# A change to a kernel

A Trainium2 kernel in Tile. Each change is traced through the code before it is run; then its result is given, and at the end why.

## The inputs

From the reference program:

~~~python
D_MODEL = 2048
BATCH = 1
SEQ = 256
DEPTH = 2
HEAD_DIM = 128
ROPE_THETA = 10000.0
BLOCK_Q = 128
EPS = 1e-6
NEG_INF = -1e30
A_HEADS = 8
A_KV_HEADS = 2
IDX_HEADS = 16
IDX_DIM = 128
IDX_TOPK = 256
CONV_CH = 1024
CONV_WIDTH = 31
C_HEADS = 8
N_BRANCH = 3
A_WIDTH = A_HEADS * HEAD_DIM
A_KV_WIDTH = A_KV_HEADS * HEAD_DIM
C_WIDTH = C_HEADS * HEAD_DIM
SPLITS = (A_WIDTH, A_KV_WIDTH, A_KV_WIDTH, A_WIDTH,
          IDX_HEADS * IDX_DIM, IDX_DIM, IDX_HEADS,
          2 * CONV_CH, CONV_CH,
          C_WIDTH, C_WIDTH, C_WIDTH, C_WIDTH,
          N_BRANCH * D_MODEL)
IN_WIDTH = sum(SPLITS)
kernel_name = "hybrid_dsa_conformer_stickbreak_block"
_drawn_inputs = setup_inputs
def setup_inputs(seed: int = 0) -> dict:
    key = jax.random.key(seed)
    ks = jax.random.split(key, 14)
    f32 = jnp.float32
    nrm = lambda k, shape, scale: jax.random.normal(k, shape, f32) * scale
    return {
        "x": nrm(ks[0], (BATCH, SEQ, D_MODEL), 1.0),
        "norm_w": 1.0 + nrm(ks[1], (DEPTH, D_MODEL), 0.02),
        "w_in": nrm(ks[2], (DEPTH, D_MODEL, IN_WIDTH), D_MODEL ** -0.5),
        "conv_w": nrm(ks[3], (DEPTH, CONV_WIDTH, 1, CONV_CH), CONV_WIDTH ** -0.5),
        "conv_b": nrm(ks[4], (DEPTH, CONV_CH), 0.01),
        "conv_ln_w": 1.0 + nrm(ks[5], (DEPTH, CONV_CH), 0.02),
        "conv_ln_b": nrm(ks[6], (DEPTH, CONV_CH), 0.01),
        "w_a_out": nrm(ks[7], (DEPTH, A_WIDTH, D_MODEL), A_WIDTH ** -0.5),
        "w_b_out": nrm(ks[8], (DEPTH, CONV_CH, D_MODEL), CONV_CH ** -0.5),
        "w_c_out": nrm(ks[9], (DEPTH, C_WIDTH, D_MODEL), C_WIDTH ** -0.5),
        "w_out": nrm(ks[10], (DEPTH, D_MODEL, D_MODEL), (2.0 * D_MODEL) ** -0.5),
        "final_norm_w": 1.0 + nrm(ks[11], (D_MODEL,), 0.02),
    }
def setup_inputs(seed=0):
    import zlib
    import numpy as np
    out = dict(_drawn_inputs(seed))
    spreads = {}
    factors = {'norm_w': 4.499, 'conv_b': 8.0, 'conv_ln_w': 8.0, 'conv_ln_b': 8.0, 'final_norm_w': 2.91}
    for name, (base, spread) in spreads.items():
        noise = np.random.default_rng([zlib.crc32(name.encode()), seed]).standard_normal(out[name].shape)
        drawn = base * np.exp(spread * noise) if base else spread * noise
        out[name] = __import__('jax').numpy.asarray(drawn.astype(out[name].dtype))
    for name, factor in factors.items():
        out[name] = (out[name] * factor).astype(out[name].dtype)
    return out
~~~

## The kernel

This version passes the check below. Parts that the changes do not touch are left out, as marked.

~~~python
from contextlib import ExitStack, nullcontext
from functools import partial
import concourse.bass as bass
import concourse.tile as tile
from concourse import mybir
from concourse._compat import with_exitstack
F32 = mybir.dt.float32
F32R = mybir.dt.float32r
U16 = mybir.dt.uint16
AF = mybir.ActivationFunctionType
ALU = mybir.AluOpType
AX = mybir.AxisListType
P = 128
S = 256
NT = S // P
D = 2048
KD = D // P
CW = 1024
KC = CW // P
DEPTH = 2
NH = 8
NIH = 16
TOPK = 64
TAPS = 31
PRE = 2
URGENT = 10 ** 6
EPS = 1e-6
NEG = -1e30
TAKEN = -3e38
RATES = (1.2, 1.1, 2.1)
LEAD = 4
TURN = (8, 8)
EARLY = (4, 6)
LATE = (6, 6)
MERGED = ((3, 7), (3, 6), (3, 5))
FAST = ((0, 0), (0, 1))
SCALE = float(128 ** -0.5)
WI_SCALE = float(16 ** -0.5 * 128 ** -0.5)
O_QA, O_KA, O_VA, O_ZA = 0, 1024, 1280, 1536
O_QI, O_KI, O_WI = 2560, 4608, 4736
O_UA, O_UG, O_ZB = 4752, 5776, 6800
O_QC, O_KC, O_VC, O_ZC, O_G = 7824, 8848, 9872, 10896, 11920
P_CW, P_CB, P_LW, P_LB, P_END = 0, 248, 256, 264, 272
C_NW, C_X, C_ID, C_ONE, C_CB, C_SM, C_UP, C_COS, C_SIN, C_PR = (
    0, 32, 544, 672, 800, 1056, 1184, 1312, 1568, 1824)
C_END = C_PR + DEPTH * P_END
@with_exitstack
def trunk(ctx: ExitStack, tc: tile.TileContext, x, xt, w_in, w_a, w_b, w_c, w_out,
          fnw, consts, out):
    nc = tc.nc
    cp = ctx.enter_context(tc.tile_pool(name="consts", bufs=1))
    wp = ctx.enter_context(tc.tile_pool(name="weights", bufs=1))
    sp = ctx.enter_context(tc.tile_pool(name="slots", bufs=1))
    tp = ctx.enter_context(tc.tile_pool(name="temps", bufs=1))
    dp = ctx.enter_context(tc.tile_pool(name="scratch", bufs=1, space=bass.MemoryType.DRAM))
    ap = ctx.enter_context(tc.tile_pool(name="acc", bufs=2, space=bass.MemoryType.PSUM))
    mp = ctx.enter_context(tc.tile_pool(name="mm", bufs=2, space=bass.MemoryType.PSUM))
    cst = cp.tile([P, C_END], F32, name="cst")
    xin = x.rearrange("(t p) d -> p t d", p=P)
    first = [None]
    def queued():
        return tc.issue_after(first[0].ins) if first[0] is not None else nullcontext()
    idle = tp.tile([P, P], F32, tag="dg", bufs=1, name="idle")
    nc.vector.memset(idle, 0.0)
    eps = cp.tile([P, 1], F32, name="eps")
# ... lines 66 to 69 left out
    upper_r, ones_r = (cp.tile([P, P], F32R, name=n) for n in ("upper_r", "ones_r"))
    def heads(a, n):
        return a.unsqueeze(1).to_broadcast([a.shape[0], n, a.shape[-1]])
# ... lines 73 to 78 left out
    def nm(s):
        uid[0] += 1
        return f"{s}_{uid[0]}"
    def slot(dt=F32):
        return sp.tile([P, KC, S], dt, tag="s8", bufs=12, name=nm("s8"))
    def big():
        return [slot(), slot()]
    def at(b, k):
        return b[k // KC][:, k % KC, :]
    def parts(n, own=()):
        own = list(own)
        return own + [slot(F32R).rearrange("p (k w) t -> p k w t", w=2) for _ in range(n // 4 - len(own))]
    def part(b, i, k, n=1, ts=slice(0, S)):
        return b[k // 4][:, k % 4:k % 4 + n, i, ts]
    def hi(b, k, n=1, ts=slice(0, S)):
        return part(b, 0, k, n, ts)
    def lo(b, k, n=1, ts=slice(0, S)):
        return part(b, 1, k, n, ts)
    def split_at(b, k, n, src, ts=slice(0, S)):
        split(hi(b, k, n, ts), lo(b, k, n, ts), src)
    def mm_tile():
        return mp.tile([P, 1024], F32, tag="mm", name=nm("mm"))
    def acc_tile():
        return ap.tile([P, 2, 512], F32, tag="acc", name=nm("acc"))
    def t4(dt=F32):
        return tp.tile([P, 1024], dt, tag="t4", bufs=8, name=nm("t4"))
    def ev():
        return tp.tile([P, 512], F32, tag="ev", bufs=3, name=nm("ev"))
    def small(w=16, bufs=8):
        return tp.tile([P, w], F32, tag=f"sm{w}", bufs=bufs, name=nm("sm"))
    waiting = []
    count = [0]
    stages = []
    def advance(e):
        try:
            e[1] = count[0] + next(e[0])
        except StopIteration:
            (stages if e in stages else turns).remove(e)
    turns = []
    def background(mm):
        for es in (turns, stages[:2]):
            due = sorted((e for e in es if e[1] <= count[0]), key=lambda e: e[1])
            for e in due[:pace[0]]:
                with tc.issue_after(mm.ins), tc.issue_after(lows[0].ins), tc.issue_after(highs[0].ins):
                    advance(e)
    def settle():
        while turns:
            advance(turns[0])
    def words(slots):
        if slots:
            both = sp.tile([P, 4096], U16, tag="s8", bufs=12, name=nm("s8"))
            return both[:, :2048], both[:, 2048:]
        return tuple(tp.tile([P, 2048], U16, tag="t4", bufs=8, name=nm("t4")) for _ in range(2))
    def turn_in(src, dst, then=None, slots=True, turn=TURN, early=False):
        own, cols = words(slots)
        rows = own.rearrange("p (t w d) -> p t w d", t=NT, w=2)
        s16 = src.bitcast(U16).rearrange("p t (d w) -> p t d w", w=2)
        with tc.high_priority():
            for i in range(2):
                nc.scalar.copy(rows[:, :, i, :], s16[:, :, :, i])
        def steps():
            yield turn[0]
            with tc.high_priority() if turn in MERGED else nullcontext():
                for t in range(NT):
                    nc.sync.dma_start(cols.rearrange("p (g t) -> p g t", g=8)[:, :, t * P:(t + 1) * P],
                                      own[:, t * 1024:(t + 1) * 1024], transpose=True)
            yield turn[1]
            halves_ = cols.rearrange("p (w f t) -> p w f t", w=2, f=4)
            into = own.bitcast(F32).rearrange("p (f t) -> p f t", f=4) if dst is None else dst
            d16 = into.bitcast(U16).rearrange("p f (t w) -> p f t w", w=2)
            bound = turn == LATE or turn in MERGED
            with tc.issue_after(lows[0].ins) if bound else nullcontext(), tc.high_priority() if bound else nullcontext():
                nc.vector.tensor_copy(d16[:, :, :, 1], halves_[:, 1])
            with tc.issue_after(highs[0].ins) if bound else nullcontext(), tc.high_priority() if bound else nullcontext():
                (nc.vector.tensor_copy if early else nc.scalar.copy)(d16[:, :, :, 0], halves_[:, 0])
            more = None
            if dst is None:
                more = then(into, cols.bitcast(F32).rearrange("p (f t) -> p f t", f=4))
            elif then is not None:
                more = then()
            if hasattr(more, "send"):
                yield from more
        turns.append([steps(), count[0] + 0])
        advance(turns[-1])
    def start(gen):
        stages.append([gen, 0])
        return stages[-1]
    def finish():
        while stages:
            advance(stages[0])
    hold = [False]
    pace = [1]
    sums = []
    def add_taps():
        while sums:
            sums.pop(0)()
    def drain(after):
        with tc.issue_after(after.ins):
            add_taps()
        if hold[0]:
            return
        if waiting and waiting[0][0] <= 0:
            with tc.issue_after(highs[0].ins):
                for f in waiting.pop(0)[1]:
                    f()
        for it in waiting:
            it[0] -= 1
    def flush():
        while waiting:
            for f in waiting.pop(0)[1]:
                f()
            add_taps()
        add_taps()
# ... lines 192 to 194 left out
    highs = [None]
    def paced(dst, src):
        mark, copy = small(3, 12), small(5, 4)
        with tc.high_priority():
            nc.scalar.copy(mark, landed[0][:, 0, 0:3])
        seen = nc.gpsimd.tensor_copy(copy[:, :3], mark)
        with tc.issue_after(seen.ins):
            nc.gpsimd.dma_start(dst, src)
    def operands(shape):
        return tuple(wp.tile(shape, F32R, tag=t, bufs=3, name=nm(t)) for t in ("wh", "wl"))
    def load_unit(w, k0, kn, segs, dst=None):
        n = sum(c for _, c in segs)
        raw = wp.tile([P, kn, n], F32, tag="raw", bufs=6, name=nm("raw"))
# ... lines 208 to 227 left out
    def high(u):
        with tc.high_priority():
            highs[0] = nc.scalar.copy(u[1], u[0])
        landed[0] = u[1].bitcast(F32)
    def low(u):
        with tc.high_priority():
            sub = nc.vector.tensor_sub(u[2], u[0], u[1].bitcast(F32))
        lows[0] = sub
        drain(sub)
    def unit(*args, **kw):
        u = load_unit(*args, **kw)
        high(u)
        low(u)
        return u[1:]
    def mult(o, lhsT, rhs, start, stop):
        newest[0] = nc.tensor.matmul(o, lhsT, rhs, start=start, stop=stop, skip_group_check=True)
        return newest[0]
    def chunk_T(w, c0, n, act, nk, t0=0):
        acc = acc_tile()
        nf = n // P
        nt = S - t0
        ku = min(8, 1024 // n)
        for k0 in range(0, nk, ku):
            wh, wl = unit(w, k0, ku, [(c0, n)])
            for k in range(ku):
                both = act[(k0 + k) // 4][:, (k0 + k) % 4, :, t0:]
                for f in range(nf):
                    mult(acc[:, f, :2 * nt].rearrange("p (w t) -> p w t", w=2), wh[:, k, f * P:(f + 1) * P],
                         both, k0 + k == 0, False)
            for k in range(ku):
                for f in range(nf):
                    mm = mult(acc[:, f, :nt], wl[:, k, f * P:(f + 1) * P], hi(act, k0 + k)[:, 0, t0:],
                              False, k0 + k == nk - 1)
            background(mm)
        return acc[:, :nf, :2 * nt]
    def total(acc, dst):
        with tc.high_priority():
            nt = acc.shape[2] // 2
            nc.scalar.copy(dst, acc[:, :, nt:])
            nc.vector.tensor_add(dst, acc[:, :, :nt], dst)
    def summed(acc):
        nf = acc.shape[1]
        v = ev()[:, :nf * acc.shape[2] // 2]
        v3 = v.rearrange("p (f t) -> p f t", f=nf)
        total(acc, v3)
        return v, v3
# ... lines 274 to 289 left out
    def token_products(accs, n, w_, act, k0, ku, nk, ts):
        for i, j in ((0, 0), (1, 0), (0, 1)):
            for t, acc in zip(ts, accs):
                for k in range(ku):
                    a = part(act, i, k0 + k, 1, slice(t * P, (t + 1) * P))[:, 0, :]
                    mm = mult(acc[:, :n], a, w_[j][:, k, :], k0 + k == 0 and i == 0 and j == 0,
                              k0 + k == nk - 1 and j == 1)
        return mm
    def chunk_steps(w, segs, act, nk, ku=2, whole=False):
        acc = acc_tile()
        n = sum(c for _, c in segs)
        accs = [acc[:, t, :] for t in range(NT)]
        for k0 in range(0, nk, ku):
            background(token_products(accs, n, unit(w, k0, ku, segs), act, k0, ku, nk, range(NT)))
            yield
        return acc if whole else accs
    def chunk_W(w, c0, act):
        acc = acc_tile()
        for k0 in range(0, KD, 2):
            background(token_products([acc[:, t, :] for t in range(NT)], 512, unit(w, k0, 2, [(c0, 512)]), act, k0, 2, KD,
                                      range(NT)))
        return acc
    def chunk_N(*args, **kw):
        steps = chunk_steps(*args, **kw)
        while True:
            try:
                next(steps)
            except StopIteration as e:
                return e.value
# ... lines 319 to 333 left out
    def warm_sqrt():
        d = small(1, 2)
        tc.keep_in_program_order(nc.scalar.activation(d, eps, AF.Sqrt))
    def diag_cols(r):
        dg = tp.tile([P, S], F32, tag="dg", bufs=1, name=nm("dg"))
        with tc.high_priority(offset=URGENT):
            for t in range(NT):
                nc.vector.tensor_scalar(dg[:, t * P:(t + 1) * P], ident, r[:, t:t + 1], None, op0=ALU.mult)
        return dg
    def split(h, l, src):
        nc.scalar.copy(h, src)
        nc.vector.tensor_sub(l, src, h.bitcast(F32))
    def pair(n):
        return tuple(tp.tile([P, n], F32R, tag=t, bufs=2, name=nm(t)) for t in ("ph", "pl"))
    def rope(acc, dst, halves=None):
# ... lines 349 to 352 left out
        with tc.high_priority():
            nc.scalar.copy(sw[0:64, :], a[64:128, :])
            nc.scalar.copy(sw[64:128, :], a[0:64, :])
            s3 = sw.rearrange("p (h t) -> p h t", h=nh)
            nc.vector.tensor_mul(dst, a3, cos2[:, :nh, S - nt:])
            nc.vector.tensor_mul(s3, s3, sin2[:, :nh, S - nt:])
            nc.vector.tensor_add(dst, dst, s3)
            if halves is not None:
                halves(dst)
    def complete(e):
        while e in stages:
            advance(e)
    def gate(c0, o, b, w, hx, park=None, slots=True, turn=TURN, need=()):
        def gated(k, z, v):
            for e in need:
                complete(e)
            nc.scalar.activation(v, z, AF.Silu)
            nc.vector.tensor_mul(z, v, o[:, k:k + 4, :])
            b.extend(parts(4))
            split_at(b, k, 4, z)
            if park is not None:
                for i in range(k, k + 4, 2):
                    nc.gpsimd.dma_start(park[:, i:i + 2], part(b, slice(0, 2), i, 2))
        for k in range(0, KC, 4):
            turn_in(chunk_W(w, c0 + k * P, hx), None, partial(gated, k), slots, turn)
    def taps(yT, cv, pr, c0, q):
        d = TAPS - 1 - q
        last = d == 0
        o = cv[:, c0:c0 + 4, :] if last else t4().rearrange("p (c t) -> p c t", c=4)
        for i in range(4):
            c = c0 + i
            wq = pr[:, P_CW + c * TAPS + q:P_CW + c * TAPS + q + 1]
            if last:
                nc.scalar.activation(o[:, i, :], yT[:, c, :], AF.Identity, scale=wq,
                                     bias=pr[:, P_CB + c:P_CB + c + 1])
            else:
                nc.scalar.activation(o[:, i, :S - d], yT[:, c, :S - d], AF.Copy, scale=wq)
        if not last:
            to = cv[:, c0:c0 + 4, d:]
            sums.append(lambda: nc.vector.tensor_add(to, to, o[:, :, :S - d]))
    def x_squares(xc, ssq, q, ts, offset=URGENT):
        n = xc[0].shape[-1]
        sq = ev()
        with tc.high_priority(offset=offset):
            for xt, t in zip(xc, ts):
                nc.scalar.activation(sq[:, :n], xt, AF.Square, accum_out=ssq[:, t, q:q + 1])
    def x_turn(xc, ps=None, k0=0, k1=4):
        if ps is None:
            ps = mm_tile().rearrange("p (k t) -> p k t", t=S)
        for kk in range(k0, k1):
            for i in range(NT):
                nc.tensor.transpose(ps[:, kk, i * P:(i + 1) * P], xc[:, i, kk * P:(kk + 1) * P], ident)
        return ps
    def x_parts(ps, xn, k, nw, n):
        xT, ux = xn
        xs = xT[k // KC][:, k % KC:k % KC + n, :]
        nc.vector.tensor_mul(xs, ps, nw[:, k:k + n].unsqueeze(2).to_broadcast([P, n, S]))
        split_at(ux, k, n, xs)
    def ssq_total(ssq):
        s = small(2)[:, :ssq.shape[1]]
        with tc.high_priority(offset=URGENT):
            nc.vector.reduce_sum(s, ssq, axis=AX.X)
        return s
    x1 = dp.tile([NT, P, D], F32, name="x1")
    parked = [dp.tile([P, KC, 2, S], F32R, name=f"parked{b}") for b in range(3)]
    gates = [dp.tile([NT, P, D], F32, name=f"gates{b}") for b in range(3)]
    xn = (big(), parts(KD))
    def load_x(k):
        with tc.high_priority(offset=URGENT), queued():
            dma = nc.sync.dma_start(xn[0][k // KC][:, k % KC:k % KC + 2, :], xt[:, k:k + 2, :])
        first[0] = dma
    with tc.high_priority(offset=URGENT):
        for c0, c1 in ((0, C_X + S), (C_X + S, C_ID)):
# ... lines 426 to 429 left out
    for layer in range(DEPTH):
# ... lines 431 to 433 left out
        hx = parts(KD)
        xT, ux = xn
        rb = tp.tile([P, S], F32, tag="rb", bufs=1, name=nm("rb"))
        seg = [[(O_UG, 512)], [(O_UA, 512)]]
        with tc.manual_schedule(engines={nc.vector.engine}), ExitStack() as order:
            def x_pair(k, xT=xT, layer=layer):
                if layer == 0 and k == 0:
                    return cst[:, C_X:C_ID].rearrange("p (k t) -> p k t", k=2)
                return xT[k // KC][:, k % KC:k % KC + 2, :]
            def scale_x(i):
                k = i * 2
                xs = x_pair(k)
                if layer:
                    nc.vector.tensor_mul(xs, xs, heads(rb, 2))
                else:
                    for j in range(2):
                        nc.vector.scalar_tensor_tensor(xs[:, j, :], xs[:, j, :], nw[:, k + j:k + j + 1], rb,
                                                       op0=ALU.mult, op1=ALU.mult)
                nc.scalar.copy(hi(hx, k, 2), xs)
            def low_x(i):
                k = i * 2
                xs = x_pair(k)
                nc.vector.tensor_sub(lo(hx, k, 2), xs, hi(hx, k, 2).bitcast(F32))
            def spread(v):
                rps = mm_tile()
                with tc.high_priority(offset=URGENT), tc.issue_after(newest[0].ins):
                    nc.tensor.matmul(rps[:, :S], ones, v, start=True, stop=True)
                nc.scalar.copy(rb, rps[:, :S])
            def roots(v):
                rps = mm_tile()
                with tc.high_priority(offset=URGENT), tc.issue_after(newest[0].ins):
                    for t in range(NT):
                        nc.tensor.matmul(rps[:, t:t + 1], v[:, t * P:(t + 1) * P], ones[:, :1], start=True, stop=True)
                state["r"] = rsqrt_mean(rps[:, :NT], D)
                state["dg"] = diag_cols(state["r"])
# ... lines 469 to 486 left out
            def load(n=1):
                for _ in range(n):
                    if todo:
                        loaded.append(load_unit(w, *todo.pop(0)))
            def convert(n=1):
                for _ in range(n):
                    if loaded:
                        u = loaded.pop(0)
                        high(u)
                        low(u)
                        ready.append(u)
            def advance_units(k0):
                load()
                convert()
                return next_unit(k0), None
            def next_unit(k0):
                _, wh, wl = ready.pop(0)
                return [(k0 + k, (wh[:, k, :], wl[:, k, :])) for k in range(wh.shape[1])]
            state = {}
            def x_high(k):
                for j in range(k, k + 2):
                    nc.scalar.activation(hi(ux, j)[:, 0, :], x_pair(k)[:, j - k, :], AF.Copy, scale=nw[:, j:j + 1])
            def x_low(k):
                for j in range(k, k + 2):
                    nc.vector.scalar_tensor_tensor(lo(ux, j)[:, 0, :], x_pair(k)[:, j - k, :], nw[:, j:j + 1],
                                                   hi(ux, j)[:, 0, :].bitcast(F32), op0=ALU.mult, op1=ALU.subtract)
# ... lines 513 to 526 left out
            def step(k):
                x_high(k)
                high(loaded[0])
                x_low(k)
                for n in range(2 if k == 2 else 1):
                    if n:
                        high(loaded[0])
                    low(loaded[0])
                    ready.append(loaded.pop(0))
                for q in {4: (0,), 6: (2, 4), 8: (6,), 10: (8,), 12: (10, 12), 14: (14,)}.get(k, ()):
                    x_square(q)
# ... lines 538 to 555 left out
                    def between():
                        step(2)
                        load_x(6)
                        load()
# ... lines 560 to 572 left out
            def start_1(k0):
                if k0 == 2:
                    x_parts(x_turn(tail), xn, 12, nw, 4)
                if k0 == 14:
                    state["r"] = rsqrt_mean(ssq_total(ssq), D)
                    state["dg"] = diag_cols(state["r"])
                return advance_units(k0)
# ... lines 580 to 596 left out
        yT, cv = slot(), slot()
        for j in range(2):
# ... lines 599 to 605 left out
            else:
# ... lines 607 to 612 left out
                del g, a
            def begin(j=j, yT=yT, cv=cv, pr=pr):
                for q in reversed(range(TAPS)):
                    waiting.append([4, [partial(taps, yT, cv, pr, j * 4, q)]])
                    if q % 8 == 0:
                        waiting.append([4, []])
            turn_in(u, yT[:, j * 4:j * 4 + 4, :], begin, turn=(TURN, EARLY)[j == 0], early=True)
        qcT = slot()
# ... lines 621 to 632 left out
        def diag(b):
            return (b[:, :512].rearrange("p (h t) -> p h t", h=2)[:, :, 0:P],
                    b[:, 512:768].rearrange("p (h t) -> p h t", h=2))
        def stick(h0, qcT=qcT, kcT=kcT, vcr=vcr, diag=diag):
# ... lines 637 to 640 left out
            for q in range(2):
                nc.tensor.matmul(ps[:, 512 + q * P:512 + (q + 1) * P], kcT[:, h0 + q, P:S],
                                 qcT[:, h0 + q, P:S], start=True, stop=True)
            nk, lb = t4(), t4()
            ab = nc.scalar.activation(nk[:, :768], ps[:, :768], AF.Abs)
# ... lines 646 to 656 left out
            for d in diag(nk):
                nc.vector.tensor_mul(d, d, smask2)
            pr_ = pair(768)
            nc.scalar.copy(pr_[0], nk[:, :768])
            yield 1
            nc.vector.tensor_sub(pr_[1], nk[:, :768], pr_[0].bitcast(F32))
            yield 2
            pc = mm_tile()
            for i, v in enumerate(pr_):
                nc.tensor.matmul(pc[:, :512], upper_r, v[:, :512], start=i == 0, stop=False)
            for i, v in enumerate(pr_):
                nc.tensor.matmul(pc[:, :512].rearrange("p (h t) -> p h t", h=2)[:, :, P:S], ones_r,
                                 v[:, 512:768].rearrange("p (h t) -> p h t", h=2), start=False, stop=i == 1)
            for i, v in enumerate(pr_):
                nc.tensor.matmul(pc[:, 512:768], upper_r, v[:, 512:768], start=i == 0, stop=i == 1)
# ... lines 672 to 687 left out
        pace[0] = 2
# ... lines 689 to 692 left out
        ki = tp.tile([P, 2 * S], F32R, tag="ki", bufs=1, name=nm("ki")).rearrange("p (i c t) -> p i c t", i=2, c=1)
# ... lines 694 to 703 left out
        wf = wi[:, 0, :].rearrange("p (g q) -> p g q", q=2)
        nc.scalar.copy(wp_[0:64], wf[64:128, :, 0])
        nc.scalar.copy(wp_[64:128], wf[64:128, :, 1])
        rope(chunk_T(w, O_KA, 256, hx, KD), kaT)
        qaT = slot()
        def spin(q4):
            for h in range(0, 4, 2):
                a3 = q4[:, h:h + 2, :]
                yield 1
                s3 = ev().rearrange("p (h t) -> p h t", h=2)
                nc.scalar.copy(s3[0:64], a3[64:128])
                nc.scalar.copy(s3[64:128], a3[0:64])
                yield 1
                nc.vector.tensor_mul(a3, a3, cos2)
                nc.vector.tensor_mul(s3, s3, sin2)
                yield 1
                nc.vector.tensor_add(a3, a3, s3)
        for h in range(0, NH, 4):
            turn_in(chunk_W(w, O_QA + h * P, hx), qaT[:, h:h + 4, :], partial(spin, qaT[:, h:h + 4, :]), slots=h == 0)
        finish()
        qa2 = slot(F32R).rearrange("p a b -> p (a b)").rearrange("p (i h t) -> p i h t", i=2, h=NIH)
        qb2 = [slot(F32R).rearrange("p a b -> p (a b)").rearrange("p (h t) -> p h t", h=NIH) for _ in range(2)]
        nq = S - TOPK
        def rotate(h, v4):
            w4 = t4()[:, :4 * nq].rearrange("p (h t) -> p h t", h=4)
            yield 1
            nc.scalar.copy(w4[0:64], v4[64:128])
            nc.scalar.copy(w4[64:128], v4[0:64])
            nc.vector.tensor_mul(v4, v4, cos4[:, :, TOPK:])
            yield 1
            nc.vector.tensor_mul(w4, w4, sin4[:, :, TOPK:])
            nc.vector.tensor_add(v4, v4, w4)
            yield 1
            hs = slice(h, h + 4)
            nc.scalar.copy(qa2[:, 0, hs, :], v4[:, :, :TOPK])
            nc.scalar.copy(qb2[0][:, hs, :], v4[:, :, TOPK:])
            yield 1
            nc.vector.tensor_sub(qa2[:, 1, hs, :], v4[:, :, :TOPK], qa2[:, 0, hs, :].bitcast(F32))
            nc.vector.tensor_sub(qb2[1][:, hs, :], v4[:, :, TOPK:], qb2[0][:, hs, :].bitcast(F32))
        for h in range(0, NIH, 2):
            if h % 4 == 0:
                v4 = t4()[:, :4 * nq].rearrange("p (h t) -> p h t", h=4)
            total(chunk_T(w, O_QI + h * P, 256, hx, KD, TOPK), v4[:, h % 4:h % 4 + 2, :])
            if h % 4:
                turns.append([rotate(h - 2, v4), count[0]])
                advance(turns[-1])
        settle()
        pace[0] = 1
        bias = {}
        def chosen(sc, bs, cb):
            for n in range(TOPK // 8):
                m8 = small(8)[-sc.shape[0]:]
                nc.vector.max(m8, sc)
                nc.vector.match_replace(sc, m8, sc, TAKEN)
                if n % 2:
                    yield 1
            nc.vector.tensor_scalar(bs, sc, -2e38, NEG, op0=ALU.is_gt, op1=ALU.mult)
            nc.vector.tensor_tensor(bs, bs, cb, op=ALU.min)
        three = ((0, 0), (0, 1), (1, 0))
        def index_near(qa2=qa2, ki=ki, wp_=wp_, bias=bias):
            cb = cst[:, C_CB + P:C_CB + S]
            sc = tp.tile([P, S], F32, tag="sc", bufs=2, name=nm("sc"))
            bs = tp.tile([P, S], F32, tag="bias", bufs=2, name=nm("bias"))
            nc.vector.tensor_copy(sc[:, :P], cb)
            nc.vector.memset(sc[:TOPK, :P], 0.0)
            for g in range(2):
                ps = mm_tile()
                for q in range(4):
                    h = g * 8 + q * 2
                    for n, (i, j) in enumerate(three):
                        nc.tensor.matmul(ps[:, q * P:(q + 1) * P], qa2[:, i, h:h + 2, :], ki[:, j, 0, :P],
                                         start=n == 0, stop=n == 2)
                rl = t4()
                nc.scalar.activation(rl[:, :4 * P], ps[:, :4 * P], AF.Relu)
                yield 1
                for q in range(4):
                    nc.vector.scalar_tensor_tensor(sc[:, :P], rl[:, q * P:(q + 1) * P],
                                                   wp_[:, g * 4 + q:g * 4 + q + 1], sc[:, :P],
                                                   op0=ALU.mult, op1=ALU.add)
            near, even = sc[TOPK:, :P], sc[TOPK:, P:]
            nc.scalar.copy(even, sc[:TOPK, :P])
            nc.vector.tensor_add(near, near, even)
            nc.vector.tensor_copy(bs[:TOPK, :P], cb[:TOPK])
            yield 1
            yield from chosen(near, bs[TOPK:, :P], cb[TOPK:])
            bias[0] = bs
        def index_far(qb2=qb2, ki=ki, wi=wi, bias=bias):
            cb = cst[:, C_CB:C_CB + S]
            sc = tp.tile([P, S], F32, tag="sc", bufs=2, name=nm("sc"))
            bs = tp.tile([P, S], F32, tag="bias", bufs=2, name=nm("bias"))
            for g in range(NIH // 4):
                ps = mm_tile()
                for q in range(4):
                    for n, (i, j) in enumerate(three):
                        nc.tensor.matmul(ps[:, q * S:(q + 1) * S], qb2[i][:, g * 4 + q, :], ki[:, j, 0, :],
                                         start=n == 0, stop=n == 2)
                rl = t4()
                nc.scalar.activation(rl, ps, AF.Relu)
                yield 1
                for q in range(4):
                    hd = g * 4 + q
                    nc.vector.scalar_tensor_tensor(sc, rl[:, q * S:(q + 1) * S], wi[:, 1, hd:hd + 1],
                                                   cb if hd == 0 else sc, op0=ALU.mult, op1=ALU.add)
            yield 1
            yield from chosen(sc, bs, cb)
            bias[1] = bs
            hold[0] = False
        start(index_far())
        start(index_near())
        def early(b, j):
            a = chunk_N(w, [(O_G + b * D + j * 512, 512)], hx, KD)
            sg_ = t4().rearrange("p (t d) -> p t d", t=NT)
            with tc.high_priority():
                for t in range(NT):
                    nc.scalar.activation(sg_[:, t, :], a[t], AF.Sigmoid)
            nc.gpsimd.dma_start(gates[b][:, :, j * 512:(j + 1) * 512].rearrange("t p d -> p t d"), sg_)
        def attend(t, c, qaT=qaT, kaT=kaT, va=va, bias=bias):
# ... lines 821 to 823 left out
            for q in range(4):
                nc.tensor.matmul(ps[:, q * n:(q + 1) * n], qaT[:, c * 4 + q, ts_], kaT[:, c, :n],
                                 start=True, stop=True)
            lg = t4()
# ... lines 828 to 842 left out
            for s in range(t + 1):
                yield 1
                for i in range(2):
                    nc.scalar.copy(rows[:, s, i], s16[:, s, :, :, i])
            yield 2
            for s in range(t + 1):
# ... lines 849 to 854 left out
            for s in range(t + 1):
                nc.vector.tensor_copy(d16[:, s, :, :, 1], c16[:, 1, s])
                nc.scalar.copy(d16[:, s, :, :, 0], c16[:, 0, s])
            yield 1
            ph, pl = pair(1024)
            split(ph[:, :4 * n], pl[:, :4 * n], into)
            yield 2
            po = mm_tile()
            for s in range(t + 1):
                for i, (u, v) in enumerate(((va[0], ph), (va[0], pl), (va[1], ph))):
                    nc.tensor.matmul(po[:, :512], u[:, s, c * P:(c + 1) * P], v[:, s * 512:(s + 1) * 512],
                                     start=s == 0 and i == 0, stop=s == t and i == 2)
            nc.scalar.copy(qaT[:, c * 4:c * 4 + 4, ts_], po[:, :512].rearrange("p (h t) -> p h t", h=4))
        sparse = []
        for t in range(NT):
            for c in range(2):
                sparse.append(start(attend(t, c)))
        for j in range(4):
            early(1, j)
        def conv_norm(cv=cv, pr=pr):
            while waiting or sums:
                yield 1
            work = t4()
            ph_ = pair(512)[0]
            def fold(w_, first, second):
                w4 = w_.rearrange("p (c t) -> p c t", c=4)
                nc.vector.tensor_add(w4, first, second)
                nc.vector.tensor_add(w_[:, :512], w_[:, :512], w_[:, 512:])
                nc.vector.tensor_add(w_[:, :S], w_[:, :S], w_[:, S:2 * S])
                h, l = ph_[:, :S], ph_[:, S:2 * S]
                nc.scalar.activation(h, w_[:, :S], AF.Copy, scale=1.0 / CW)
                nc.vector.scalar_tensor_tensor(l, w_[:, :S], 1.0 / CW, h.bitcast(F32), op0=ALU.mult, op1=ALU.subtract)
            def means():
                ps = mm_tile()
                for i in range(2):
                    nc.tensor.matmul(ps[:, :S], ones_r, ph_[:, i * S:(i + 1) * S], start=i == 0, stop=i == 1)
                return ps
            fold(work, cv[:, :4, :], cv[:, 4:, :])
            yield 3
            ps = means()
            sq = [t4().rearrange("p (c t) -> p c t", c=4) for _ in range(2)]
            for i in range(2):
                cs = cv[:, i * 4:i * 4 + 4, :]
                nc.vector.tensor_sub(cs, cs, heads(ps[:, :S], 4))
                nc.scalar.activation(sq[i], cs, AF.Square)
                yield 1
            fold(work, *sq)
            yield 3
            vs = means()
            r = rsqrt_mean(vs[:, :S], 1, t4())
            for i in range(2):
                cs = cv[:, i * 4:i * 4 + 4, :]
                yield 1
                nc.vector.tensor_mul(cs, cs, heads(r, 4))
                yield 1
                for c in range(4):
                    cc = i * 4 + c
                    lw, lb = pr[:, P_LW + cc:P_LW + cc + 1], pr[:, P_LB + cc:P_LB + cc + 1]
                    nc.scalar.activation(cs[:, c, :], cs[:, c, :], AF.Silu, bias=lb, scale=lw)
        normed = start(conv_norm())
        gate(O_ZC, qcT, [], w, hx, parked[2])
        gb = []
        gate(O_ZB, cv, gb, w, hx, slots=False, turn=LATE, need=[normed])
        flush()
        fast = FAST
        mix = [slot(F32R).rearrange("p a b -> p (a b)").rearrange("p (k i t) -> p k i t", k=KC, i=2)
               for _ in range(4)]
        def mixtures():
            for h in range(2):
                f = []
                for u in range(2):
                    v = t4().rearrange("p (k t) -> p k t", k=4)
                    nc.vector.tensor_add(v, hx[2 * u + h][:, :, 0, :].bitcast(F32), hx[2 * u + h][:, :, 1, :].bitcast(F32))
                    f.append(v)
                (a11, a21), (a12, a22) = ((v[:, :, :P], v[:, :, P:]) for v in f)
                m1, m2 = (t4().rearrange("p (n k t) -> p n k t", n=2, k=4) for _ in range(2))
                yield 1
                for n, (o, x_, y_, op) in enumerate((
                        (m1[:, 0], a21, a22, ALU.subtract), (m1[:, 1], m1[:, 0], a11, ALU.subtract),
                        (m2[:, 0], a12, m1[:, 1], ALU.add), (m2[:, 1], a11, a21, ALU.subtract))):
                    nc.vector.tensor_tensor(o, x_, y_, op=op)
                    split(mix[n][:, 4 * h:4 * h + 4, 0, :], mix[n][:, 4 * h:4 * h + 4, 1, :], o)
                    yield 1
        start(mixtures())
        gate(O_ZA, qaT, [], w, hx, parked[0], slots=False, turn=LATE, need=sparse)
        finish()
        mg = [v.rearrange("p a b -> p (a b)").rearrange("p (j t d) -> p j t d", j=2, t=NT) for v in big()]
        def turn(j, mg=mg):
            yield 3
            ps = mm_tile().rearrange("p (k t) -> p k t", t=S)
            for kk in range(4):
                for t in range(NT):
                    nc.tensor.transpose(ps[:, kk, t * P:(t + 1) * P], mg[j // 2][:, j % 2, t, kk * P:(kk + 1) * P],
                                        ident)
            mx[j], = parts(4)
            with tc.high_priority():
                split_at(mx, j * 4, 4, ps)
        mx = [None] * 4
        def turned(j, z, v):
            split_at(mx, j * 4, 4, z)
        back = []
        def unpark(b):
            g = parts(KC)
            back.extend(partial(paced, g[k // 4][:, k % 4], parked[b][:, k]) for k in range(KC))
            return g
        kind = [0]
        def combine(gate_of=None):
            gx = gb
            for n, b in enumerate((1, 2, 0)):
                if n == 1:
                    gx = unpark(b)
                if n == 2:
                    gx = ahead
                for j in range(4):
                    if n == 1 and j == 3:
                        ahead = unpark(0)
                    if b == 1 or (b, j // 2) in fast:
                        sg_ = t4().rearrange("p (t d) -> p t d", t=NT)
                        paced(sg_, gates[b][:, :, j * 512:(j + 1) * 512].rearrange("t p d -> p t d"))
                    else:
                        kind[0] = 2
                        g = yield from chunk_steps(w, [(O_G + b * D + j * 512, 512)], hx, KD, whole=True)
                        sg_ = t4().rearrange("p (t d) -> p t d", t=NT)
                        with tc.high_priority():
                            nc.scalar.activation(sg_, g, AF.Sigmoid)
                    kind[0] = min(n, 1)
                    y = yield from chunk_steps((w_a, w_b, w_c)[b][layer], [(j * 512, 512)], gx, KC, whole=True)
                    with tc.high_priority():
                        dst = mg[j // 2][:, j % 2]
                        if n == 0:
                            nc.vector.tensor_mul(dst, y, sg_)
                        else:
                            nc.vector.tensor_mul(sg_, y, sg_)
                            nc.vector.tensor_add(dst, dst, sg_)
                    if n == 2 and j < 3:
                        mx[j], = parts(4)
                        turn_in(mg[j // 2][:, j % 2], None, partial(turned, j), False, MERGED[j])
                    elif n == 2:
                        start(turn(j))
        def mixed(n):
            return lambda i, k: mix[n][:, k, i, :]
        def plain(t, k0):
            return lambda i, k: part(hx, i, k0 + k, 1, slice(t * P, (t + 1) * P))[:, 0, :]
        def product(o, act, u, w_):
            for n, (i, j) in enumerate(((0, 0), (1, 0), (0, 1))):
                for k in range(2):
                    mult(o, act(i, 2 * u + k), w_[j][:, k, :], u == 0 and n == 0 and k == 0, u == 3 and n == 2 and k == 1)
        def summands(a_, b_, op=ALU.add, dst=None):
            o = t4().rearrange("p (k c) -> p k c", k=2) if dst is None else dst
            with tc.high_priority(), tc.issue_after(lows[0].ins):
                nc.vector.tensor_tensor(o, a_, b_, op=op)
            return o
        def halves(src):
            u = (src, *operands([P, 2, 512]))
            high(u)
            low(u)
            return u[1:]
        def strassen(b, jj):
# ... lines 1013 to 1016 left out
            for u in range(4):
                def block(k0, c):
                    return load_unit(w, k0 + 2 * u, 2, [(c0 + c, 512)], dst=(None, None))[0]
# ... lines 1020 to 1026 left out
                s6 = tp.tile([P, 1024], F32, tag=("ph", "pl")[u % 2], bufs=2, name=nm("s6")).rearrange(
# ... lines 1028 to 1047 left out
            for u in range(4):
# ... lines 1049 to 1053 left out
                yield 2
                product(o3, mixed(2), u, halves(block(KC, 512)))
                yield 1
            with tc.high_priority():
# ... lines 1058 to 1062 left out
            for q in range(2):
                j = jj * 2 + q
                back.extend(partial(paced, gates[b][t, :, j * 512:(j + 1) * 512], res[q][:, t, :])
                            for t in range(NT))
            yield 3
        plainly = combine()
        fast_ = [x_ for b, jj in fast for x_ in [strassen(b, jj)]]
        owed = -LEAD
        for _ in plainly:
            owed += RATES[kind[0]]
            if back:
                back.pop(0)()
            while owed >= 0 and fast_:
                try:
                    owed -= next(fast_[0])
                except StopIteration:
                    fast_.pop(0)
        last = layer == DEPTH - 1
        warm_sqrt()
# ... lines 1082 to 1088 left out
        else:
            ssq = small(8).rearrange("p (t j) -> p t j", t=NT)
            xn = (big(), parts(KD))
        nwn = cst[:, C_NW + (DEPTH - 1) * KD:C_NW + DEPTH * KD]
        def residual(c0, n):
            xc = t4()[:, :NT * n].rearrange("p (t d) -> p t d", t=NT)
            if layer == 0:
                nc.sync.dma_start(xc, xin[:, :, c0:c0 + n])
            else:
                nc.sync.dma_start(xc, x1[:, :, c0:c0 + n].rearrange("t p d -> p t d"))
            return xc
# ... lines 1100 to 1114 left out
        def store_x(xc, c0):
            if not last:
                n = xc.shape[-1]
                nc.scalar.dma_start(x1[:, :, c0:c0 + n].rearrange("t p d -> p t d"), xc)
# ... lines 1119 to 1126 left out
        c0, n = 1536, 256
# ... lines 1128 to 1130 left out
        c0, n = D - S, S
# ... lines 1132 to 1168 left out
def kernel(x, norm_w, w_in, conv_w, conv_b, conv_ln_w, conv_ln_b, w_a_out, w_b_out, w_c_out, w_out,
# ... lines 1170 to 1173 left out
    def col(a, k):
        return np.asarray(a).reshape(DEPTH, k, P).transpose(2, 0, 1)
# ... lines 1176 to 1185 left out
    for name, a in ins.items():
        a = np.ascontiguousarray(a)
        arrays[f"in_{name}_dram"] = a
        args.append(nc.dram_tensor(f"in_{name}_dram", a.shape, mybir.dt.from_np(a.dtype), kind="ExternalInput").ap())
    args.append(nc.dram_tensor("out_0_dram", (S, D), F32, kind="ExternalOutput").ap())
# ... lines 1191 to 1195 left out
~~~

## The check

Each version is built for the chip and then run in the instruction-level simulator with its race detector on. The run must end, and the outputs must be finite and agree with the reference within bounds. A version can fail by a data race, a semaphore race, a deadlock, NaN or inf, wrong values, a read of memory that it has not written, or a refusal by the build. The simulator fills memory that was never written with NaN and refuses most reads of bytes that still belong to an earlier tile. Tile gives a tile its slot at its first write; tiles of one tag take their slots in the order in which the code first writes them, while other ready work may be reordered; a deadlock over slots is found when the kernel is built.

## Change 1, to the kernel above

~~~diff
--- before.py
+++ after.py
@@ -158,8 +158,10 @@
                 more = then()
             if hasattr(more, "send"):
                 yield from more
-        turns.append([steps(), count[0] + 0])
-        advance(turns[-1])
+        entry = [steps(), count[0]]
+        turns.append(entry)
+        advance(entry)
+        return entry
     def start(gen):
         stages.append([gen, 0])
         return stages[-1]
@@ -360,21 +362,27 @@
             if halves is not None:
                 halves(dst)
     def complete(e):
-        while e in stages:
+        while e in stages or e in turns:
             advance(e)
     def gate(c0, o, b, w, hx, park=None, slots=True, turn=TURN, need=()):
         def gated(k, z, v):
             for e in need:
                 complete(e)
             nc.scalar.activation(v, z, AF.Silu)
+            yield 1
             nc.vector.tensor_mul(z, v, o[:, k:k + 4, :])
+            yield 1
             b.extend(parts(4))
-            split_at(b, k, 4, z)
+            nc.scalar.copy(hi(b, k, 4), z)
+            yield 1
+            nc.vector.tensor_sub(lo(b, k, 4), z, hi(b, k, 4).bitcast(F32))
             if park is not None:
                 for i in range(k, k + 4, 2):
                     nc.gpsimd.dma_start(park[:, i:i + 2], part(b, slice(0, 2), i, 2))
+        done = []
         for k in range(0, KC, 4):
-            turn_in(chunk_W(w, c0 + k * P, hx), None, partial(gated, k), slots, turn)
+            done.append(turn_in(chunk_W(w, c0 + k * P, hx), None, partial(gated, k), slots, turn))
+        return done
     def taps(yT, cv, pr, c0, q):
         d = TAPS - 1 - q
         last = d == 0
@@ -660,7 +668,7 @@
             nc.scalar.copy(pr_[0], nk[:, :768])
             yield 1
             nc.vector.tensor_sub(pr_[1], nk[:, :768], pr_[0].bitcast(F32))
-            yield 2
+            yield 3
             pc = mm_tile()
             for i, v in enumerate(pr_):
                 nc.tensor.matmul(pc[:, :512], upper_r, v[:, :512], start=i == 0, stop=False)
@@ -719,14 +727,16 @@
                 yield 1
                 nc.vector.tensor_add(a3, a3, s3)
         for h in range(0, NH, 4):
-            turn_in(chunk_W(w, O_QA + h * P, hx), qaT[:, h:h + 4, :], partial(spin, qaT[:, h:h + 4, :]), slots=h == 0)
+            turn_in(chunk_W(w, O_QA + h * P, hx), qaT[:, h:h + 4, :], partial(spin, qaT[:, h:h + 4, :]), slots=h == 0, turn=EARLY)
         finish()
+        pace[0] = 1
         qa2 = slot(F32R).rearrange("p a b -> p (a b)").rearrange("p (i h t) -> p i h t", i=2, h=NIH)
         qb2 = [slot(F32R).rearrange("p a b -> p (a b)").rearrange("p (h t) -> p h t", h=NIH) for _ in range(2)]
         nq = S - TOPK
+        rotated = []
         def rotate(h, v4):
             w4 = t4()[:, :4 * nq].rearrange("p (h t) -> p h t", h=4)
-            yield 1
+            yield 2
             nc.scalar.copy(w4[0:64], v4[64:128])
             nc.scalar.copy(w4[64:128], v4[0:64])
             nc.vector.tensor_mul(v4, v4, cos4[:, :, TOPK:])
@@ -746,9 +756,8 @@
             total(chunk_T(w, O_QI + h * P, 256, hx, KD, TOPK), v4[:, h % 4:h % 4 + 2, :])
             if h % 4:
                 turns.append([rotate(h - 2, v4), count[0]])
+                rotated.append(turns[-1])
                 advance(turns[-1])
-        settle()
-        pace[0] = 1
         bias = {}
         def chosen(sc, bs, cb):
             for n in range(TOPK // 8):
@@ -759,6 +768,9 @@
                     yield 1
             nc.vector.tensor_scalar(bs, sc, -2e38, NEG, op0=ALU.is_gt, op1=ALU.mult)
             nc.vector.tensor_tensor(bs, bs, cb, op=ALU.min)
+        def early(b, j):
+            for _ in early_steps(b, j):
+                pass
         three = ((0, 0), (0, 1), (1, 0))
         def index_near(qa2=qa2, ki=ki, wp_=wp_, bias=bias):
             cb = cst[:, C_CB + P:C_CB + S]
@@ -770,6 +782,8 @@
                 ps = mm_tile()
                 for q in range(4):
                     h = g * 8 + q * 2
+                    for e in rotated[:g * 2 + 2]:
+                        complete(e)
                     for n, (i, j) in enumerate(three):
                         nc.tensor.matmul(ps[:, q * P:(q + 1) * P], qa2[:, i, h:h + 2, :], ki[:, j, 0, :P],
                                          start=n == 0, stop=n == 2)
@@ -793,6 +807,7 @@
             bs = tp.tile([P, S], F32, tag="bias", bufs=2, name=nm("bias"))
             for g in range(NIH // 4):
                 ps = mm_tile()
+                complete(rotated[g])
                 for q in range(4):
                     for n, (i, j) in enumerate(three):
                         nc.tensor.matmul(ps[:, q * S:(q + 1) * S], qb2[i][:, g * 4 + q, :], ki[:, j, 0, :],
@@ -810,8 +825,8 @@
             hold[0] = False
         start(index_far())
         start(index_near())
-        def early(b, j):
-            a = chunk_N(w, [(O_G + b * D + j * 512, 512)], hx, KD)
+        def early_steps(b, j):
+            a = yield from chunk_steps(w, [(O_G + b * D + j * 512, 512)], hx, KD)
             sg_ = t4().rearrange("p (t d) -> p t d", t=NT)
             with tc.high_priority():
                 for t in range(NT):
@@ -858,7 +873,7 @@
             yield 1
             ph, pl = pair(1024)
             split(ph[:, :4 * n], pl[:, :4 * n], into)
-            yield 2
+            yield 4
             po = mm_tile()
             for s in range(t + 1):
                 for i, (u, v) in enumerate(((va[0], ph), (va[0], pl), (va[1], ph))):
@@ -912,10 +927,10 @@
                     lw, lb = pr[:, P_LW + cc:P_LW + cc + 1], pr[:, P_LB + cc:P_LB + cc + 1]
                     nc.scalar.activation(cs[:, c, :], cs[:, c, :], AF.Silu, bias=lb, scale=lw)
         normed = start(conv_norm())
-        gate(O_ZC, qcT, [], w, hx, parked[2])
+        gated = {2: gate(O_ZC, qcT, [], w, hx, parked[2])}
+        gated[0] = gate(O_ZA, qaT, [], w, hx, parked[0], slots=False, turn=LATE, need=sparse)
+        flush()
         gb = []
-        gate(O_ZB, cv, gb, w, hx, slots=False, turn=LATE, need=[normed])
-        flush()
         fast = FAST
         mix = [slot(F32R).rearrange("p a b -> p (a b)").rearrange("p (k i t) -> p k i t", k=KC, i=2)
                for _ in range(4)]
@@ -936,7 +951,7 @@
                     split(mix[n][:, 4 * h:4 * h + 4, 0, :], mix[n][:, 4 * h:4 * h + 4, 1, :], o)
                     yield 1
         start(mixtures())
-        gate(O_ZA, qaT, [], w, hx, parked[0], slots=False, turn=LATE, need=sparse)
+        gated[1] = gate(O_ZB, cv, gb, w, hx, slots=False, turn=LATE, need=[normed])
         finish()
         mg = [v.rearrange("p a b -> p (a b)").rearrange("p (j t d) -> p j t d", j=2, t=NT) for v in big()]
         def turn(j, mg=mg):
@@ -954,11 +969,18 @@
             split_at(mx, j * 4, 4, z)
         back = []
         def unpark(b):
+            for e in gated[b]:
+                complete(e)
             g = parts(KC)
             back.extend(partial(paced, g[k // 4][:, k % 4], parked[b][:, k]) for k in range(KC))
             return g
         kind = [0]
         def combine(gate_of=None):
+            kind[0] = 2
+            for j in range(2):
+                yield from early_steps(2, j)
+            for e in gated[1]:
+                complete(e)
             gx = gb
             for n, b in enumerate((1, 2, 0)):
                 if n == 1:
@@ -968,7 +990,7 @@
                 for j in range(4):
                     if n == 1 and j == 3:
                         ahead = unpark(0)
-                    if b == 1 or (b, j // 2) in fast:
+                    if b == 1 or (b, j // 2) in fast or (b == 2 and j < 2):
                         sg_ = t4().rearrange("p (t d) -> p t d", t=NT)
                         paced(sg_, gates[b][:, :, j * 512:(j + 1) * 512].rearrange("t p d -> p t d"))
                     else:
~~~

### Trace

1. The hunks in the diff's order.
   - `turn_in` returns its entry `[steps(), count[0]]`.
   - `complete` also drives entries of `turns`.
   - `gated` becomes a generator with three yields, and the split is written out; it touches tag s8 and DRAM `parked`. `gate` returns its entries.
   - `stick` yields 3 rather than 2 before `pc`.
   - The QA `turn_in` uses EARLY; `pace[0] = 1` moves up; `settle()` goes.
   - `rotate` yields 2 first, and its entries are kept in `rotated`; it touches qa2, qb2 and tag t4.
   - `early` wraps `early_steps`.
   - `index_near` and `index_far` complete `rotated` entries before their matmuls.
   - `attend` yields 4 before `po`.
   - The order of gates becomes ZC, ZA, flush, mixtures, ZB.
   - `unpark` completes `gated[b]` first.
   - `combine` computes `gates[2]` for j = 0 and 1 in front, completes `gated[1]`, and loads those two gates from DRAM at n = 1.

2. Does `complete` work on an entry of `turns`? `advance` removes with `(stages if e in stages else turns).remove(e)`, so an entry of either list leaves its own list and the loop ends. The `gated` generator reaches `yield from more`, since a generator has `send`. This closes.

3. Can index matmuls read qa2 or qb2 before `rotate` has written them, now that `settle()` is gone? `rotated` gets entries at h = 2, 6, 10 and 14, which rotate heads 0-3, 4-7, 8-11 and 12-15.
   - `index_far` at g = 0 uses heads 0-3 and calls `complete(rotated[0])`; at g = 3 it uses heads 12-15 and calls `complete(rotated[3])`.
   - `index_near` at g = 0 uses heads 0-7 after `rotated[:2]`; at g = 1 heads 8-15 after `rotated[:4]`.
   - `ps = mm_tile()` stands before the call, but `rotate` takes no PSUM tile, so the two do not cross. Closed by those `complete` lines.

4. Do ZA's `need=sparse` or ZB's `need=[normed]` spin for ever?
   - One `chunk_W` is 8 units. With LATE = (6, 6) and one count taken per unit, the k = 0 callback comes no earlier than 12 units after its chunk, while only 8 units remain in its gate. ZA's callback therefore falls after `flush()`, inside ZB's loop.
   - `conv_norm` loops on `while waiting or sums`, and `flush()` empties both before ZB starts.
   - `index_far` and `index_near` are first in `stages`, with roughly ten and eight advances, against 32 units of `early(1, j)` before the gates.
   - The opening lines of `attend` are left out, so its own wait is not judged.

5. Do the halves of `gb` keep their order? `b.extend(parts(4))` for k = 0 and k = 4 must come in that order, because `hi(b, k, 4)` indexes `b[k // 4]`. The k = 4 entry begins 8 units later with equal delays, `background` takes the earliest due first, and `complete` takes `gated[1]` in list order. `combine` completes both before `gx = gb` is read.

6. Slots of tag s8 (12): at ZA's second callback hx 4, cv 1, qaT 1, mix 4 and at most two parts make 12. At ZB, hx 4, mix 4, cv 1 and gb 2 make 11. When mg comes, hx 4, mix 4, gb 2 and mg 2 make 12. No excess shows there.

7. Is `gates[2]` for j = 0 and 1 written before it is read? `early_steps(2, j)` ends with `nc.gpsimd.dma_start(gates[b]...)` at the head of `combine`, and the `paced(sg_, gates[b]...)` read at n = 1 is traced later. Tile orders the two. `parked[2]` likewise: `unpark` completes `gated[2]`, and that includes the park DMAs.

8. Now the reload that `unpark` promises. Its lines are `g = parts(KC)` and `back.extend(partial(paced, g[k // 4][:, k % 4], parked[b][:, k]) for k in range(KC))`. It writes nothing into g: it queues 8 closures. The only place that runs them is the driving loop, `for _ in plainly: ... if back: back.pop(0)()`, one per yield of `combine`. So g[0] gets its first write only after a yield that follows `unpark`.

9. By hand, the passing code at n = 1, b = 2, j = 0: `unpark(2)` queues 8 loads. (2, 0) is not in `fast`, as FAST is ((0, 0), (0, 1)), so the else branch runs `chunk_steps(w, O_G..., hx, KD, whole=True)`. KD = 16 with ku = 2 gives 8 yields, hence 8 pops, which is exactly the 8 loads when nothing else stands in `back`. Only then does the branch product read `gx`. The gate chunk was the cover for the reload.

10. The changed code at the same place: the condition `(b == 2 and j < 2)` is true. The branch allocates `sg_`, calls `paced(sg_, ...)` and yields nothing. Then `kind[0] = 1`, and `chunk_steps((w_a, w_b, w_c)[2][layer], [(0, 512)], gx, KC, whole=True)` starts. Its first trip, k0 = 0, runs `token_products(accs, n, unit(...), act, 0, 2, 8, range(NT))` before its first `yield`. That issues `mult(acc[:, :n], a, ...)` with `a = part(gx, 0, 0, ...)` and the same for k = 1.

11. Could a pop have come in between? From `gx = unpark(b)` to that matmul there is no yield of `combine`: the last one was the end of n = 0, j = 3, before `unpark` ran. `complete` inside `unpark` advances gates and never touches `back`. So at k0 = 0 none of the 8 loads has been issued. At k0 = 2 one pop has happened, at most k = 0 loaded, while k = 2 and 3 are read; at k0 = 4 at most two; at k0 = 6 at most three. Older `strassen` stores in `back` would only delay them more. The whole product for j = 0 thus reads mostly tiles without data, and j = 1 begins after four pops at most, again with no gate chunk.

12. Can Tile mend it by ordering? It derives dependences from accesses already traced, and the write comes later in the trace, so the load is ordered behind the read. The tile has no slot at that read, since a slot comes with the first write.

13. `unpark(0)` at n = 1, j = 3 keeps its cover: j = 3 still runs a gate chunk of 8 yields and then a product of 4 before n = 2. Only `unpark(2)` loses it.

14. Weighing: steps 2 to 7 close on printed lines, apart from the hidden opening of `attend`. Steps 8 to 12 give a fault that holds on every schedule, in layer 0: the first product of branch 2 reads `gx` before its reload from `parked[2]` is issued. The forecast is a read of tile memory that was never written; NaN downstream would be the later sign of the same fault.

Verdict before the run: it reads memory that it has not written, or goes out of bounds (chance of passing: 3 in 100).

### Result

The version read memory that it had not written, or went out of bounds.

~~~text
RuntimeError: Attempt to read data for sbuf tensor s8_1180_6633 (id: 1115) accessed memory that's potentially conflicting with
  - s8_1001_5798 (line 83, id: 943)
~~~

## Trying a fix

Steps 8 to 12 found it. The refused read of `s8_1180_6633` (id 1115) is likely the first read of the reload tile from `unpark(2)`, which has no write yet; the bytes still carry `s8_1001_5798` (id 943). Line 83 is the slot definition. A repair must restore eight yields before that product without uncovering `unpark(0)`, so the two early gate columns become 1 and 2.

~~~diff
--- before.py
+++ after.py
@@ -978,5 +978,5 @@
         def combine(gate_of=None):
             kind[0] = 2
-            for j in range(2):
+            for j in (1, 2):
                 yield from early_steps(2, j)
             for e in gated[1]:
@@ -991,5 +991,5 @@
                     if n == 1 and j == 3:
                         ahead = unpark(0)
-                    if b == 1 or (b, j // 2) in fast or (b == 2 and j < 2):
+                    if b == 1 or (b, j // 2) in fast or (b == 2 and j in (1, 2)):
                         sg_ = t4().rearrange("p (t d) -> p t d", t=NT)
                         paced(sg_, gates[b][:, :, j * 512:(j + 1) * 512].rearrange("t p d -> p t d"))
~~~

Column 0 again runs a gate chunk of 8 yields, so the 8 reloads are issued before the product when nothing else stands in `back`. Column 3 keeps 8 + 4 yields for `unpark(0)`. Total yields before n = 2 stay those of the passing kernel. The risk is four `strassen` stores entering `back` on the last yield of n = 0: up to three are tolerated, a fourth delays the final reload too long. Slot order in the moved gates is a second risk. Chance of passing: 77 in 100.

The patched version passed the check.

The pass confirms that a gate chunk before the first product of branch 2 closes the unwritten read; nothing ran on a chip. The patch cures it and keeps two early chunks, giving up only column 0 as one of them. The cause's "must restore eight yields" is too strong where `back` is empty: there five suffice, since k = 6 and 7 are read after three more. No line enforces the margin, and `strassen` stores ahead in `back` can use it up in `unpark(2)`.

## Why change 1 failed

The deciding rule is that a load counts as issued when its closure runs, not when it is queued, and that a read traced before the write cannot be ordered behind it. It comes from the code and from Tile's dependence tracking by access history. Before the change, the inline gate chunk protected these lines. A chip would be harmed too: the product would use stale SBUF data (not run).

The trace in hindsight. The trace's forecast was right, and steps 10 and 11 decided it. Step 4 takes one count per unit, though the increment of `count` is not printed, and leaves the hidden opening of `attend` unjudged, so step 14's statement that steps 2 to 7 otherwise close on printed lines goes too far. Step 8's claim about the only place that pops `back` cannot see the omitted lines after the loop. Step 13 does not count `strassen` stores queued ahead, so its 12 yields for 8 loads leave room for seven such stores at most: k = 6 and 7 are first read after three more pops. In the patched version that cover is the same, and the 8 yields before the first product of branch 2 leave room for three. The pass shows that the margin held, but not how many stores stood in `back`. The results do not show the layer, or whether `g[0]` or `g[1]` was hit.

To carry over. Where loads wait in a queue that is drained once per generator yield, count the yields left between queueing and first read whenever a change removes or moves the work that yielded, and count entries queued ahead too.
